# A change to a kernel

A Trainium2 kernel in raw Bass. Each change is traced through the code before it is run; then its result is given, and at the end why.

## The inputs

From the reference program:

~~~python
D_MODEL = 1024
BATCH = 1
SEQ = 1024
DEPTH = 1
PLE_DIM = 256
N_HEADS = 16
N_KV_HEADS = 2
HEAD_DIM = 64
GROUP = N_HEADS // N_KV_HEADS
ATTN_WIDTH = N_HEADS * HEAD_DIM
KV_WIDTH = N_KV_HEADS * HEAD_DIM
CONV_WIDTH = D_MODEL
CONV_KERNEL = 31
WINDOW = 128
BLOCK = 128
ROPE_DIM = HEAD_DIM // 4
ROPE_THETA = 500000.0
N_BRANCH = 2
EPS = 1e-6
MAX_POS_OFFSET = 1024
COL_SIZES = (CONV_WIDTH, CONV_WIDTH, CONV_WIDTH,
             ATTN_WIDTH, KV_WIDTH, KV_WIDTH, ATTN_WIDTH,
             D_MODEL, D_MODEL)
IN_WIDTH = sum(COL_SIZES)
kernel_name = "hybrid_conformer_conv_swa_sink_gated_merge"
_drawn_inputs = setup_inputs
def setup_inputs(seed: int = 0) -> dict:
    key = jax.random.key(seed)
    ks = jax.random.split(key, 20)
    f32 = jnp.float32
    x = jax.random.normal(ks[0], (BATCH, SEQ, D_MODEL), f32)
    p = jax.random.normal(ks[1], (DEPTH, BATCH, SEQ, PLE_DIM), f32)
    offsets = jax.random.randint(ks[2], (BATCH, 1), 0, MAX_POS_OFFSET, dtype=jnp.int32)
    positions = offsets + jnp.arange(SEQ, dtype=jnp.int32)[None, :]
    w_in = jax.random.normal(ks[3], (DEPTH, D_MODEL, IN_WIDTH), f32) * D_MODEL ** -0.5
    ln_pre = 1.0 + 0.05 * jax.random.normal(ks[4], (DEPTH, D_MODEL), f32)
    ln_post = 1.0 + 0.05 * jax.random.normal(ks[5], (DEPTH, D_MODEL), f32)
    w_dw = jax.random.normal(ks[6], (DEPTH, CONV_KERNEL, CONV_WIDTH), f32) * CONV_KERNEL ** -0.5
    b_dw = 0.02 * jax.random.normal(ks[7], (DEPTH, CONV_WIDTH), f32)
    conv_ln_g = 1.0 + 0.05 * jax.random.normal(ks[8], (DEPTH, CONV_WIDTH), f32)
    conv_ln_b = 0.02 * jax.random.normal(ks[9], (DEPTH, CONV_WIDTH), f32)
    w_pw = jax.random.normal(ks[10], (DEPTH, CONV_WIDTH, CONV_WIDTH), f32) * CONV_WIDTH ** -0.5
    sinks = 0.5 * jax.random.normal(ks[11], (DEPTH, N_HEADS), f32)
    w_br_conv = jax.random.normal(ks[12], (DEPTH, CONV_WIDTH, D_MODEL), f32) * CONV_WIDTH ** -0.5
    w_br_attn = jax.random.normal(ks[13], (DEPTH, ATTN_WIDTH, D_MODEL), f32) * ATTN_WIDTH ** -0.5
    w_out = jax.random.normal(ks[14], (DEPTH, D_MODEL, D_MODEL), f32) * D_MODEL ** -0.5
    w_ple_gate = jax.random.normal(ks[15], (DEPTH, D_MODEL, D_MODEL), f32) * D_MODEL ** -0.5
    w_ple_proj = jax.random.normal(ks[16], (DEPTH, PLE_DIM, D_MODEL), f32) * PLE_DIM ** -0.5
    return {"x": x, "p": p, "positions": positions, "w_in": w_in, "ln_pre": ln_pre,
            "ln_post": ln_post, "w_dw": w_dw, "b_dw": b_dw, "conv_ln_g": conv_ln_g,
            "conv_ln_b": conv_ln_b, "w_pw": w_pw, "sinks": sinks, "w_br_conv": w_br_conv,
            "w_br_attn": w_br_attn, "w_out": w_out, "w_ple_gate": w_ple_gate,
            "w_ple_proj": w_ple_proj}
def setup_inputs(seed=0):
    import zlib
    import numpy as np
    out = dict(_drawn_inputs(seed))
    spreads = {}
    factors = {'conv_ln_b': 4.323, 'sinks': 8.0}
    for name, (base, spread) in spreads.items():
        noise = np.random.default_rng([zlib.crc32(name.encode()), seed]).standard_normal(out[name].shape)
        drawn = base * np.exp(spread * noise) if base else spread * noise
        out[name] = __import__('jax').numpy.asarray(drawn.astype(out[name].dtype))
    for name, factor in factors.items():
        out[name] = (out[name] * factor).astype(out[name].dtype)
    return out
~~~

## The kernel

This version passes the check below. Parts that the changes do not touch are left out, as marked.

~~~python
from contextlib import ExitStack
import concourse.bass as bass
from concourse import mybir
F32 = mybir.dt.float32
F32R = mybir.dt.float32r
I32 = mybir.dt.int32
U32 = mybir.dt.uint32
ALU = mybir.AluOpType
ACT = mybir.ActivationFunctionType
AX_X = mybir.AxisListType.X
P = 128
D = 1024
S = 1024
KT = D // P
HALF = 512
PLE_KT = 2
TAPS = 31
PAD = TAPS - 1
HEADS = 16
NB = S // P
HD = 64
SUB = 32
EPS = 1e-6
SCALE = HD ** -0.5
ROT = 16
LAST_PARTS = (slice(0, 128), slice(128, 256), slice(256, 512), slice(512, 768), slice(768, 1024))
NEG = -3.0e38
MAGIC = 12582912.0
TWO_PI = (6.28125, 0.0019350051879882812, 3.0199159819567e-07)
A0 = 0
K_TILE, V_TILE = 32, 33
Q0 = 34
C0 = 42
D0 = 50
E0 = 58
F0 = 66
G0 = 74
H0 = 82
I0 = 98
TILES = 114
WTILES = 98
PLE_STEPS = 2
FIRST = 4 * P
WARM_UP = 12
PLE_FREES = (1, 1, 1, 3, 1, 1, 2, 1)
COL = {name: 8 * j for j, name in enumerate(("ln_pre", "ln_post", "ln_g", "ln_b", "b_dw"))}
COL_TAPS = 40
COL_INV = COL_TAPS + KT * TAPS
COL_SGN = COL_INV + 1
NCOL = COL_SGN + 1
def build(nc, dram):
    with ExitStack() as ctx:
        def sem(name):
            return ctx.enter_context(nc.semaphore(name))
        KB = 1024
        start = (nc.sbuf_base + 31) // 32 * 32
        RA, RB, RC, RD, RE = (start + 32 * KB * j for j in range(5))
        W = start + 160 * KB
        G = W + 24 * KB
        def at(name, shape, dt, offset):
            return nc.alloc_sbuf_tensor_at(name, [P] + shape, dt, offset=offset)
# ... lines 62 to 97 left out
        wout = at("wout", [KT, S], F32, RC)
        x1_hi = at("x1_hi", [KT, S], F32R, RE)
        x1_lo = at("x1_lo", [KT, S], F32R, RD)
        result = at("result", [KT, S], F32, RA)
        ple_all = at("ple_all", [KT, S], F32, RB)
        w_raw = at("w_raw", [2, KT * P], F32, W)
        w_hi = at("w_hi", [2, KT * P], F32R, W + 8 * KB)
        w_lo = at("w_lo", [2, KT * P], F32R, W + 16 * KB)
# ... lines 106 to 136 left out
        psg = ctx.enter_context(nc.psum_tensor("psg", [P, 2, S], F32))
        psb = ctx.enter_context(nc.psum_tensor("psb", [P, 4, HALF], F32))
# ... lines 139 to 152 left out
        w_lo_ready = sem("w_lo_ready")
        tile_done = sem("tile_done")
        ps_free = [sem("ps_free0"), sem("ps_free1")]
# ... lines 156 to 191 left out
        diag_lo_ready = sem("diag_lo_ready")
        centred = sem("centred")
        packed = [sem(f"packed{n}") for n in range(2)]
        unpacked = [sem(f"unpacked{n}") for n in range(2)]
        last_roped = sem("last_roped")
        rope_done = sem("rope_done")
        k_dup = sem("k_dup")
        v_turned = sem("v_turned")
        v_ready = sem("v_ready")
        scores_done = sem("scores_done")
        scores_read = sem("scores_read")
        prev_used = sem("prev_used")
        max_ready = sem("max_ready")
        exp_done = sem("exp_done")
        probs_ready = sem("probs_ready")
        turned = sem("turned")
        pt_masked = sem("pt_masked")
        pt_copied = sem("pt_copied")
        pv_done = sem("pv_done")
        o_ready = sem("o_ready")
        ln_scaled = sem("ln_scaled")
        ln_tanh = sem("ln_tanh")
        ln_full = sem("ln_full")
        out_ready = [sem("out_ready0"), sem("out_ready1")]
        stored = sem("stored")
        XT, XR, PT, WALL, COLS, CONST, POS, SINKS, OUT = (dram[n] for n in (
            "xT", "x_rows", "pT", "weights", "cols", "masks", "positions", "sinks_b", "outT"))
        GATES, PLE = dram["gates"], dram["ple"]
        banks01 = psb[:, 0:2, :].rearrange("p b s -> p (b s)")
        def score_banks(jp):
            return psb[:, 2 * jp:2 * jp + 2, :].rearrange("p b (h k) -> p (b h) k", h=2)
        psg_banks = psg[:].rearrange("p slot (b c) -> p (slot b) c", b=2)
        QUARTER = HALF // 2
        LAST_P = 2 * NB - 1
        def gate_bank(p):
            return psg_banks[:, 3 * (p % 2), :]
        def bank_pair(p):
            return slice(2, 4) if p % 2 or p > LAST_P else slice(0, 2)
        def whole_bank(p):
            return 2 if p % 2 == 0 else 1
        def turn_place(p, side, jp):
            if p == LAST_P:
                return 2 + side, jp * QUARTER
            if side == 0:
                return whole_bank(p), jp * QUARTER
            return bank_pair(p).start + jp, 0
        def four(g, jp):
            return slice(8 * g + 4 * jp, 8 * g + 4 * jp + 4)
        def col(name, k):
            return cols[:, k + COL[name]:k + COL[name] + 1]
        class Chain:
            def __init__(self, eng, s):
                self.eng, self.s, self.base, self.n = eng, s, 0, 0
            def step(self, ins):
                ins.then_inc(self.s, 1)
                self.n += 1
            def wait(self):
                self.eng.wait_ge(self.s, self.base + self.n)
            def enter(self, i, per, first=0):
                self.before, self.per = self.base + self.n, per
                self.base, self.n = (i - first) * per + self.before, 0
            def leave(self, times):
                assert self.n == self.per, (self.n, self.per)
                self.base, self.n = self.before + self.per * times, 0
        def pack_of(j):
            return (0, j + 1) if j < 3 else (1, j - 3)
        def ple_slot(t):
            return (0, 1, None, 0, 1, None, 1, None)[t]
        def ple_freed(t):
            slot = ple_slot(t)
            return ple_free if slot is None else ps_free[slot]
        P_PARTS = [(k, slice(h * HALF, (h + 1) * HALF)) for k in range(PLE_KT) for h in range(2)]
        def x1_beside(m):
            return ((), (0, 1), (2,), (3,), (4,), (5,), (6,), (7,))[m]
        def ple_beside(m):
            return ((), (0,), (1,), (2,), (3,), (4,), (5,), (6, 7))[m]
        def early_gates(m):
            return (2 * m, 2 * m + 1) if m < KT // 2 else ()
        def norm_beside(m):
            return ((0,), (1, 2), (3,), (4, 5), (6,), (7,), (), ())[m]
        block = ctx.enter_context(nc.Block())
        @block.sync
        def _(sp):
            def load_weights(step, slot, need=None):
                if need is not None:
                    sp.wait_ge(w_lo_ready, need)
                sp.dma_start(w_raw[:, slot, :], WALL[:, step, :]).then_inc(w_loaded[slot], 16)
            def spill_ple(t):
                sp.wait_ge(ple_freed(t), (1, 1, 1, 4, 2, 2, 4, 3)[t])
                sp.dma_start(PLE[:, t, :], ple_out[:, t, :]).then_inc(ple_spilled[t], 16)
# ... lines 282 to 307 left out
            def load_tile(t):
                load_weights(t + PLE_STEPS, t % 2, t + 1)
            def pack(j):
                n, c = pack_of(j)
                sp.wait_ge(ps_free[j % 2], (Q0 + j) // 2 + 5)
                for par in range(2):
                    sp.dma_start(packs[n][32 * c + 16 * par:32 * c + 16 * par + ROT, :],
                                 qo[par * HD:par * HD + ROT, j, :]).then_inc(packed[n], 16)
            def unpack(n):
                sp.wait_ge(rope_done, n + 1)
                for j in range(3 * n, 3 * n + 3):
                    c = pack_of(j)[1]
                    for par in range(2):
                        sp.dma_start(qo[par * HD:par * HD + ROT, j, :],
                                     packs[n][32 * c + 16 * par:32 * c + 16 * par + ROT, :]).then_inc(unpacked[n], 16)
# ... lines 323 to 335 left out
            unpack(0)
            for g in range(2):
                for half in range(2):
                    sp.dma_start(kdup[half * HD:half * HD + ROT, g, :], packs[0][ROT * g:ROT * g + ROT, :]).then_inc(k_dup, 16)
            sp.wait_ge(unpacked[0], 96)
            sp.wait_ge(k_dup, 128)
            for j in range(3, 6):
                pack(j)
                load_tile(Q0 + 4 + j)
            unpack(1)
            with sp.Fori(C0 // 2 + 1, H0 // 2) as i:
                for j in range(2):
                    load_weights(i * 2 + (PLE_STEPS + j), j, i * 2 + (j + 1))
            for first, tiles in ((H0, H0), (H0 + KT, H0), (I0, H0 + KT), (I0 + KT, H0 + KT)):
                with sp.Fori(0, KT // 2) as i:
                    for j in range(2):
                        load_weights(i * 2 + (tiles + PLE_STEPS + j), j, i * 2 + (first + j + 1))
            def store(h, m):
                sp.wait_ge(out_ready[h], m + 1)
                sp.dma_start(OUT[:, m, h * HALF:(h + 1) * HALF],
                             result[:, m, h * HALF:(h + 1) * HALF]).then_inc(stored, 16)
            for m in range(KT):
                for early in early_gates(m):
                    store(0, early)
                store(1, m)
            sp.wait_ge(stored, 16 * 2 * KT)
        @block.tensor
        def _(pe):
            def product(slot, rhs_hi, rhs_lo, ready=None, kts=KT, wslot=0, wk=0, halves=(0, 1), beside=None):
                for k in range(kts):
                    if beside is not None:
                        beside(k)
                    if ready is not None:
                        pe.wait_ge(lo_ready, ready + k + 1)
                    passes = ((w_hi, rhs_hi), (w_lo, rhs_hi), (w_hi, rhs_lo))
                    for n, (w, r) in enumerate(passes):
                        for h in halves:
                            mm = nc.tensor.matmul(psg[:, slot, h * HALF:(h + 1) * HALF],
                                                  w[:, wslot, (wk + k) * P:(wk + k + 1) * P],
                                                  r[:, k, h * HALF:(h + 1) * HALF],
                                                  start=(k == 0 and n == 0), stop=(k == kts - 1 and n == 2))
                mm.then_inc(tile_done, 1)
            def first_pair():
                order = [(slot, k) for k in range(KT - 3) for slot in range(2)]
                order += [(slot, k) for slot in range(2) for k in range(KT - 3, KT)]
                for slot, k in order:
                    passes = ((w_hi, h_hi), (w_lo, h_hi), (w_hi, h_lo))
                    if (slot, k) == (1, 0):
                        passes = ((w_hi, h_hi), (w_hi, h_lo), (w_lo, h_hi))
                    if k == 0:
                        pe.wait_ge(w_hi_ready, PLE_STEPS + 1 + slot)
                        pe.wait_ge(ps_free[slot], KT // 2)
                    if slot == 0:
                        pe.wait_ge(hi_ready, k + 1)
                    for n, (w, r) in enumerate(passes):
                        if k == 0 and w is w_lo:
                            pe.wait_ge(w_lo_ready, PLE_STEPS + 1 + slot)
                        if slot == 0 and r is h_lo:
                            pe.wait_ge(lo_ready, k + 1)
# ... lines 395 to 398 left out
                    if k == KT - 1:
                        mm.then_inc(tile_done, 1)
            def tile(a2, j, rhs_hi, rhs_lo, ready=None, halves=(0, 1), beside=None):
                pe.wait_ge(w_lo_ready, a2 * 2 + (j + PLE_STEPS + 1))
                pe.wait_ge(ps_free[j], a2 + 4)
                product(j, rhs_hi, rhs_lo, ready, wslot=j, halves=halves, beside=beside)
            def pairs(first, last, rhs_hi, rhs_lo, ready=None, halves=(0, 1)):
                with pe.Fori(first // 2, last // 2) as i:
                    tile(i, 0, rhs_hi, rhs_lo, ready, halves)
                    tile(i, 1, rhs_hi, rhs_lo, None, halves)
            def late_pair(first, rhs_hi, rhs_lo, ready, half):
# ... lines 410 to 412 left out
                for slot, k in order:
                    if k == 0:
                        pe.wait_ge(w_lo_ready, first + slot + PLE_STEPS + 1)
                        pe.wait_ge(ps_free[slot], first // 2 + 4)
                    if slot == 0:
# ... lines 418 to 421 left out
                    if k == KT - 1:
                        mm.then_inc(tile_done, 1)
            def norm_pair(first, rhs_hi, rhs_lo, ready, half, h):
                blocks = (range(NB // 2), range(NB // 2, NB))[h]
                def sum_squares(k):
                    if k == 6:
                        mean_square(sq_used, (h + 1) * KT, blocks)
                def roots(k):
                    if k == 3:
                        broadcast((h + 4,), (h,), diag_hi, diag_hi[:, NB // 2:])
                tile(first // 2, 0, rhs_hi, rhs_lo, ready, (half,), sum_squares)
                tile(first // 2, 1, rhs_hi, rhs_lo, None, (half,), roots)
            def mean_square(ready, count, blocks=range(NB), bank=2):
                pe.wait_ge(ready, count)
                for c in blocks:
                    mm = nc.tensor.matmul(psb[:, bank, c:c + 1], sums[:, c * P:(c + 1) * P], ones[:, 0:1].bitcast(F32),
                                          start=True, stop=True)
                mm.then_inc(msq_done, 1)
            def broadcast(counts, banks=(0, 1), hi=diag_hi, lo=diag_lo):
                for h, (n, bank) in enumerate(zip(counts, banks)):
                    for part, (source, ready) in enumerate(((hi, diag_ready), (lo, diag_lo_ready))):
                        pe.wait_ge(ready, n)
                        dg = source[:].rearrange("p c q -> p (c q)")
                        mm = nc.tensor.matmul(psb[:, bank, :], ones[:], dg[:, h * HALF:(h + 1) * HALF],
                                              start=(part == 0), stop=(part == 1))
                mm.then_inc(bcast_done, 1)
            def ple_pass(t, k, n, h):
                slot = ple_slot(t)
                cols_k = slice((k * 4 + t % 4) * P, (k * 4 + t % 4 + 1) * P)
                w, r = ((wp_hi, p_hi), (wp_lo, p_hi), (wp_hi, p_lo))[n]
                out = psb[:, 2 + h, :] if slot is None else psg[:, slot, h * HALF:(h + 1) * HALF]
                mm = nc.tensor.matmul(out, w[:, t // 4, cols_k], r[:, k, h * HALF:(h + 1) * HALF],
                                      start=(k == 0 and n == 0), stop=(k == PLE_KT - 1 and n == 2))
                if (k, n, h) == (PLE_KT - 1, 2, 1):
                    mm.then_inc(tile_done, 1)
            def ple_step(t, k):
                for n in range(3):
                    for h in range(2):
                        ple_pass(t, k, n, h)
            def ple_tile(t):
                for k in range(PLE_KT):
                    ple_step(t, k)
# ... lines 464 to 496 left out
            def turn_values(k):
                if k != 1:
                    return
                pe.wait_ge(ps_free[1], 4 + V_TILE // 2 + 1)
                for c in range(NB):
                    mm = nc.tensor.transpose(psb[:, 2 + c // 4, (c % 4) * P:(c % 4 + 1) * P], v_t[:, c * P:(c + 1) * P], ident[:])
                mm.then_inc(v_turned, 1)
# ... lines 504 to 556 left out
            def half_evicted(p):
                n, h = divmod(p, 2)
                if h == 0:
                    pe.wait_ge(half_free, n + 1)
                else:
                    pe.wait_ge(ps_free[n % 2], (C0 + n) // 2 + 5)
            def out_of(p, side, par):
                return psg_banks[par * HD:(par + 1) * HD, bank_pair(p + 1).start + side, QUARTER:HALF]
            def heads_of(turned_rows, par):
                return turned_rows.rearrange("p (jp par j) q -> p par jp (j q)", jp=2, par=2)[:, par]
            def outputs(p):
# ... lines 568 to 582 left out
                for side in range(2):
                    for par in range(2):
                        mm = nc.tensor.matmul(out_of(p, side, par), vmix[:, n, gs], heads_of(pt_all[:, side], par),
                                              start=(n == 0), stop=True)
                mm.then_inc(pv_done, 1)
            def attention(p):
                n, h = divmod(p, 2)
# ... lines 590 to 596 left out
                if h == 0:
                    pe.wait_ge(w_lo_ready, t + PLE_STEPS + 1)
                if n == 0:
                    pe.wait_ge(ps_free[h], C0 // 2 + 4)
# ... lines 601 to 604 left out
                for k in range(KT):
# ... lines 606 to 610 left out
                    for m, (w, r) in enumerate(((w_hi, h_hi), (w_lo, h_hi), (w_hi, h_lo))):
                        mm = nc.tensor.matmul(gate_bank(p), w[:, t % 2, k * P:(k + 1) * P], r[:, k, half],
                                              start=(k == 0 and m == 0), stop=(k == KT - 1 and m == 2))
                mm.then_inc((half_done, tile_done)[h], 1)
            for p in range(2 * NB):
                attention(p)
            def attention_end(k):
                if k == 1:
                    outputs(LAST_P - 1)
                elif k == 2:
                    turn(LAST_P)
                elif k == 5:
                    outputs(LAST_P)
            def conv_mean(k):
                if k != 1:
                    return
                pe.wait_ge(sums_hi_ready, 1)
                pe.wait_ge(sums_lo_ready, 1)
                for part, source in enumerate((sums_hi[:], sums_lo[:])):
                    for h in range(2):
                        mm = nc.tensor.matmul(psb[:, h, :], ones[:], source[:, h * HALF:(h + 1) * HALF],
                                              start=(part == 0), stop=(part == 1))
                mm.then_inc(mean_done, 1)
            pe.wait_ge(half_free, NB)
            pe.wait_ge(pt_copied, 2 * LAST_P)
            pe.wait_ge(o_ready, LAST_P - 1)
            tile(D0 // 2, 0, h_hi, h_lo, beside=attention_end)
            pe.wait_ge(o_ready, 2 * NB)
            tile(D0 // 2, 1, h_hi, h_lo, beside=conv_mean)
            pairs(D0 + 2, D0 + 6, h_hi, h_lo)
            tile(D0 // 2 + 3, 0, h_hi, h_lo, beside=lambda k: mean_square(var_summed, KT + 1) if k == 1 else None)
            tile(D0 // 2 + 3, 1, h_hi, h_lo, beside=lambda k: broadcast((3, 3), hi=diag_ln_hi, lo=diag_ln_lo) if k == 1 else None)
            pairs(E0, F0, o_hi, o_lo, KT)
            pairs(F0, G0, c_hi, c_lo, 2 * KT)
            pairs(G0, H0, y_hi, y_lo, 3 * KT)
            late_pair(H0, m_hi, m_lo, 4 * KT, 0)
            pairs(H0 + 2, H0 + KT, m_hi, m_lo, None, (0,))
            H1, I1 = H0 + KT, I0 + KT
            norm_pair(H1, m_hi, m_lo, None, 1, 0)
            pairs(H1 + 2, I0, m_hi, m_lo, None, (1,))
            norm_pair(I0, x1_hi, x1_lo, 5 * KT, 0, 1)
            pairs(I0 + 2, I1, x1_hi, x1_lo, None, (0,))
            pairs(I1, TILES, x1_hi, x1_lo, 6 * KT, (1,))
        @block.gpsimd
        def _(pool):
            own = Chain(pool, pool_own)
            nc.gpsimd.memset(ones[:].bitcast(F32), 1.0).then_inc(init_done, 1)
            own.step(nc.gpsimd.memset(expo[:], -0.5))
            pool.wait_ge(ones_rounded, 1)
            own.wait()
            own.step(nc.gpsimd.tensor_tensor(rstd[:], ones[:, 0:NB].bitcast(F32), expo[:], ALU.pow))
            nc.gpsimd.memset(sums[:], 0.0).then_inc(csum_done, 1)
            def rsqrt(n, c=slice(0, NB)):
                pool.wait_ge(msq_ready, n)
                own.wait()
                nc.gpsimd.tensor_tensor(rstd[:, c], mean_sq[:, c], expo[:, c], ALU.pow).then_inc(rstd_ready, 1)
            rsqrt(1, slice(0, NB // 2))
            rsqrt(2, slice(NB // 2, NB))
            pool.wait_ge(sin_ready, 1)
            own.step(nc.gpsimd.tensor_tensor(cos_t[:], v_t[:], v_t[:], ALU.mult))
            own.wait()
            nc.gpsimd.tensor_scalar(cos_t[:], cos_t[:], -2.0, 1.0, ALU.mult, ALU.add).then_inc(trig_ready, 1)
            nc.gpsimd.tensor_scalar(sin_t[:], sin_t[:], cols[:, COL_SGN:COL_SGN + 1], None, ALU.mult).then_inc(trig_ready, 1)
            pool.wait_ge(mean_done, 1)
            nc.gpsimd.memset(sums[:], 0.0).then_inc(var_summed, 1)
            rsqrt(3)
            rsqrt(4, slice(0, NB // 2))
            rsqrt(5, slice(NB // 2, NB))
        @block.scalar
        def _(act):
            def settled():
                act.nop(nofuse=True)
            def high(a2, j):
                act.wait_ge(w_loaded[j % 2], (a2 + j // 2) * 16 + 16)
                act.wait_ge(tile_done, a2 * 2 + (j + KT - 1))
                nc.scalar.activation(w_hi[:, j % 2, :], w_raw[:, j % 2, :], ACT.Copy).then_inc(w_hi_ready, 1)
            def product_done(a2, j):
                act.wait_ge(tile_done, a2 * 2 + (j + KT + 1))
            def read_out(a2, j):
                act.wait_ge(ps_free[j], a2 + 5)
            def split_high(dst, k, src, scale=1.0):
                settled()
                nc.scalar.activation(dst[:, k, :], src, ACT.Copy, scale=scale).then_inc(hi_ready, 1)
            def spill(dst, slot):
                act.dma_start(dst, ring[:, slot, :]).then_inc(spilled[slot], 16)
            act.wait_ge(w_first_loaded, 16)
            nc.scalar.activation(wp_hi[:, 0, 0:FIRST], wp_raw[:, 0, 0:FIRST], ACT.Copy).then_inc(w_first_hi, 1)
            for n, (k, part) in enumerate(P_PARTS):
# ... lines 699 to 701 left out
                act.wait_ge(p_loaded[min(n, 2)], 16)
                nc.scalar.activation(p_hi[:, k, part], p_raw[:, k, part], ACT.Copy).then_inc(p_hi_ready, 1)
            def read_ple(t):
                slot = ple_slot(t)
                src = psb[:, 2:4, :].rearrange("p b s -> p (b s)") if slot is None else psg[:, slot, :]
                act.wait_ge(tile_done, t + 1)
                nc.scalar.activation(ple_out[:, t, :], src, ACT.Copy).then_inc(ple_freed(t), PLE_FREES[t])
            def square_rows(c):
                act.wait_ge(row_loaded[c], 16)
                nc.scalar.activation(x_rows[:, c, :], x_rows[:, c, :], ACT.Square,
                                     accum_out=sq_sums[:, c:c + 1]).then_inc(rows_squared, 1)
            def first_high(j):
                act.wait_ge(w_loaded[j], 16)
                nc.scalar.activation(w_hi[:, j, :], w_raw[:, j, :], ACT.Copy).then_inc(w_hi_ready, 1)
            def h_high(k):
                act.wait_ge(full_ready, k + 1)
                split_high(h_hi, k, conv[:, k, :])
# ... lines 719 to 766 left out
            def query_pair(i, conv_over=False):
                for j in range(2):
                    high(i + Q0 // 2, j + 1)
                    product_done(i + Q0 // 2, j)
                    if conv_over:
                        act.wait_ge(conv_done, KT + 1)
                    settled()
                    nc.scalar.activation(qo[:, i * 2 + j, :], psg[:, j, :], ACT.Copy).then_inc(ps_free[j], 1)
# ... lines 775 to 785 left out
            def copy_turned(p):
                act.wait_ge(turned, p + 1)
                act.wait_ge(pv_done, p)
                if p == LAST_P:
                    for side in range(2):
                        nc.scalar.activation(pt_all[:, side].rearrange("p h q -> p (h q)"), psg_banks[:, 2 + side, :],
                                             ACT.Copy).then_inc(pt_copied, 1)
                    return
                nc.scalar.activation(pt_all[:, 0].rearrange("p h q -> p (h q)"), psg_banks[:, whole_bank(p), :],
                                     ACT.Copy).then_inc(pt_copied, 1)
                nc.scalar.activation(pt_all[:, 1].rearrange("p (jp h) q -> p jp (h q)", jp=2),
                                     psg_banks[:, bank_pair(p), 0:QUARTER], ACT.Copy).then_inc(pt_copied, 1)
# ... lines 798 to 811 left out
            def copy_outputs(p):
                n, g = divmod(p, 2)
                act.wait_ge(pv_done, p + 1)
                if p < LAST_P - 1:
                    act.wait_ge(turned, p + 2)
                nc.scalar.activation(qo[:, 4 * g:4 * g + 4, n * P:(n + 1) * P].rearrange("p m (b q) -> p b m q", b=2),
                                     psg_banks[:, bank_pair(p + 1), QUARTER:HALF].rearrange("p b (m q) -> p b m q", m=4), ACT.Copy).then_inc(o_ready, 1)
# ... lines 819 to 831 left out
            def spill_gate(n):
                act.wait_ge(gated, 2 * n + 2)
                spill(GATES[:, n + KT, :], n % 2)
            def next_high(p):
                n, h = divmod(p, 2)
                if h == 1:
                    high((C0 + n) // 2, n % 2 + 2)
# ... lines 839 to 863 left out
            def square_conv(c):
                act.wait_ge(centred, c + 1)
                if c >= 2:
                    act.wait_ge(var_summed, c)
                nc.scalar.activation(ring[:, c % 2, :], conv[:, c, :], ACT.Square).then_inc(sq_made, 1)
# ... lines 869 to 879 left out
            def load_gate(r, slot, a2):
                act.wait_ge(ps_free[slot], a2 + 4)
                act.dma_start(ring[:, slot, :], GATES[:, r, :]).then_inc(gate_loaded[slot], 16)
            def norm_tanh(k):
                act.wait_ge(ln_scaled, k + 1)
                if k >= 2:
                    act.wait_ge(ln_full, k - 1)
                nc.scalar.activation((tanh_t, work)[k % 2][:], conv[:, k, :], ACT.Tanh, bias=half_b[:, k:k + 1],
                                     scale=half_g[:, k:k + 1]).then_inc(ln_tanh, 1)
            def c_high(k):
                act.wait_ge(ln_full, k + 1)
                split_high(c_hi, k, conv[:, k, :], 0.5)
            act.wait_ge(bcast_done, 2)
            for m in range(KT):
                a2, j = (E0 + m) // 2, m % 2
                load_gate(m, j, a2)
                if m == 0:
                    act.wait_ge(tile_done, E0 + KT)
                for k in norm_beside(m):
                    norm_tanh(k)
# ... lines 900 to 920 left out
            def x_back(h, k):
                act.dma_start(x_ring[:, k % 4, :], XT[:, k, h * HALF:(h + 1) * HALF]).then_inc(x_again[k % 4], 16)
            for k in range(4):
                x_back(0, k)
            def w_out_rows(a2, j, m, h):
                half = slice(h * HALF, (h + 1) * HALF)
                settled()
                nc.scalar.activation(wout[:, m, half], psg[:, j, half], ACT.Copy)
                act.wait_ge(sq_used, m + h * KT)
                nc.scalar.activation(square[:], psg[:, j, half], ACT.Square).then_inc(ps_free[j], 1)
            def w_out_tile(a2, j, m, h):
                product_done(a2, j)
                w_out_rows(a2, j, m, h)
                high(a2, j + 2)
            def x1_high(h, k):
                half = slice(h * HALF, (h + 1) * HALF)
                act.wait_ge(full_ready, (3 + h) * KT + k + 1)
                nc.scalar.activation(x1_hi[:, k, half], wout[:, k, half], ACT.Copy).then_inc(hi_ready, 1)
                if (h, k) < (1, KT - 4):
                    x_back(h + (k + 4) // KT, (k + 4) % KT)
            def gate_tile(a2, j, m, h, more=True):
                half = slice(h * HALF, (h + 1) * HALF)
                product_done(a2, j)
                nc.scalar.activation(result[:, m, half], psg[:, j, half], ACT.Tanh, scale=0.5).then_inc(ps_free[j], 1)
                if more:
                    high(a2, j + 2)
            with act.Fori(0, KT // 2) as i:
                for j in range(2):
                    product_done(i + H0 // 2, j)
                    high(i + H0 // 2, j + 2)
                    w_out_rows(i + H0 // 2, j, i * 2 + j, 0)
            for m in range(KT):
                for k in x1_beside(m):
                    x1_high(0, k)
                w_out_tile((H0 + KT + m) // 2, m % 2, m, 1)
            for m in range(KT):
                for k in x1_beside(m):
                    x1_high(1, k)
                gate_tile((I0 + m) // 2, m % 2, m, 0)
                for k in ple_beside(m):
                    act.dma_start(ple_all[:, k, :], PLE[:, k, :]).then_inc(ple_loaded, 16)
            with act.Fori(0, KT // 2 - 1) as i:
                for j in range(2):
                    gate_tile(i + (I0 + KT) // 2, j, i * 2 + j, 1)
            gate_tile(TILES // 2 - 1, 0, KT - 2, 1, more=False)
            gate_tile(TILES // 2 - 1, 1, KT - 1, 1, more=False)
        @block.vector
        def _(dve):
            own = Chain(dve, vec)
            stt = nc.vector.scalar_tensor_tensor
            def product_done(a2, j):
                dve.wait_ge(tile_done, a2 * 2 + (j + KT + 1))
            def low(step, slot):
                dve.wait_ge(w_hi_ready, step + 1)
                nc.vector.tensor_tensor(w_lo[:, slot, :], w_raw[:, slot, :], w_hi[:, slot, :].bitcast(F32),
                                        ALU.subtract).then_inc(w_lo_ready, 1)
            def tile_low(t):
                low(t + PLE_STEPS, t % 2)
            def split_low(dst, hi, k, src, count, scale=1.0):
                dve.wait_ge(hi_ready, count)
                stt(dst[:, k, :], src, scale, hi[:, k, :].bitcast(F32), ALU.mult, ALU.subtract).then_inc(lo_ready, 1)
            def variance(n, c=slice(0, NB)):
                dve.wait_ge(msq_done, n - 2)
                nc.vector.tensor_scalar(mean_sq[:, c], psb[:, 2, c], 1.0 / D, EPS, ALU.mult, ALU.add).then_inc(msq_ready, 1)
            def variance_of_rows(c):
                dve.wait_ge(rows_squared, c.stop)
                nc.vector.tensor_scalar(mean_sq[:, c], sq_sums[:, c], 1.0 / D, EPS, ALU.mult, ALU.add).then_inc(msq_ready, 1)
            def diagonal(n, c=slice(0, NB), hi=diag_hi, lo=diag_lo, at=0):
                k = c.stop - c.start
                dve.wait_ge(rstd_ready, n)
                def scaled(into, factors, ready):
                    nc.vector.tensor_tensor(into[:, at:at + k, :], ident[:].rearrange("p (a q) -> p a q", a=1).to_broadcast([P, k, P]),
                                            factors[:, c].rearrange("p (c a) -> p c a", a=1).to_broadcast([P, k, P]),
                                            ALU.mult).then_inc(ready, 1)
                own.step(nc.vector.tensor_copy(rstd_hi[:, c], rstd[:, c]))
                scaled(hi, rstd, diag_ready)
                own.wait()
                own.step(nc.vector.tensor_tensor(rstd_lo[:, c], rstd[:, c], rstd_hi[:, c].bitcast(F32), ALU.subtract))
                own.wait()
                scaled(lo, rstd_lo, diag_lo_ready)
            dve.wait_ge(init_done, 1)
# ... lines 1002 to 1005 left out
            for n, (k, part) in enumerate(P_PARTS):
                if n == 2:
                    dve.wait_ge(w_hi_ready, 1)
                    nc.vector.tensor_tensor(wp_lo[:, 0, FIRST:], wp_raw[:, 0, FIRST:], wp_hi[:, 0, FIRST:].bitcast(F32),
                                            ALU.subtract).then_inc(w_lo_ready, 1)
                dve.wait_ge(p_hi_ready, n + 1)
                nc.vector.tensor_tensor(p_lo[:, k, part], p_raw[:, k, part], p_hi[:, k, part].bitcast(F32),
                                        ALU.subtract).then_inc(p_lo_ready, 1)
            def read_ple(t):
                slot = ple_slot(t)
                src = psb[:, 2:4, :].rearrange("p b s -> p (b s)") if slot is None else psg[:, slot, :]
                dve.wait_ge(tile_done, t + 1)
                nc.vector.tensor_copy(ple_out[:, t, :], src).then_inc(ple_freed(t), PLE_FREES[t])
            read_ple(0)
            read_ple(1)
            dve.wait_ge(w_hi_ready, 2)
            nc.vector.tensor_tensor(wp_lo[:, 1, :], wp_raw[:, 1, :], wp_hi[:, 1, :].bitcast(F32),
                                    ALU.subtract).then_inc(w_lo_ready, 1)
            read_ple(2)
            first, second = slice(0, NB // 2), slice(NB // 2, NB)
# ... lines 1026 to 1035 left out
            def norm_column(k):
                dve.wait_ge(x_loaded[k], 16)
                stt(conv[:, k, :], conv[:, k, :], col("ln_pre", k), banks01, ALU.mult, ALU.mult).then_inc(full_ready, 1)
            def low_column(k):
                dve.wait_ge(ple_spilled[k], 16)
                split_low(h_lo, h_hi, k, conv[:, k, :], k + 1)
# ... lines 1042 to 1073 left out
            def conv_input(i):
                product_done(i * 2, 1)
                dve.wait_ge(ps_free[0], i * 2 + 5)
                if i >= 2:
                    dve.wait_ge(conv_done, i)
                stt(u[i % 2][:, PAD:], tanh_t[:], 1.0, psg[:, 1, :], ALU.add, ALU.mult).then_inc(ps_free[1], 1)
            def add_to_mean(i):
                dve.wait_ge(conv_done, i + 2)
                dve.wait_ge(csum_done, i + 1)
                nc.vector.tensor_tensor(sums[:], sums[:], conv[:, i, :], ALU.add).then_inc(csum_done, 1)
            def conv_steps():
                for i in range(KT):
                    def tap(j):
                        return cols[:, COL_TAPS + i * TAPS + j:COL_TAPS + i * TAPS + j + 1]
# ... lines 1088 to 1107 left out
            def taps(n):
                for _ in range(n):
                    next(steps, None)
# ... lines 1111 to 1116 left out
            def rope(n, rows, columns, loaded):
                t, rotated = packs[n][0:rows, columns], rtmp[0:rows, columns]
                dve.wait_ge(packed[n], loaded)
                dve.wait_ge(trig_ready, 2)
                dve.nop(nofuse=True)
                own.step(nc.vector.stream_shuffle(rotated, t, swap))
                own.wait()
                own.step(nc.vector.tensor_tensor(rotated, rotated, sin_t[0:rows, columns], ALU.mult))
                own.step(nc.vector.tensor_tensor(t, t, cos_t[0:rows, columns], ALU.mult))
                own.wait()
                nc.vector.tensor_tensor(t, t, rotated, ALU.add).then_inc(rope_done, 1)
# ... lines 1128 to 1153 left out
            def heads(ap, n):
                return ap.rearrange("p (a q) -> p a q", a=1).to_broadcast([P, n, P])
# ... lines 1156 to 1169 left out
            def with_sinks(p):
                g8 = slice(8 * (p % 2), 8 * (p % 2) + 8)
                own.wait()
                own.step(stt(smax[:, g8], smax[:, g8], SCALE, sinks[:, g8], ALU.mult, ALU.max))
                own.wait()
                own.step(nc.vector.tensor_scalar(nmax[:, g8], smax[:, g8], -1.0, None, ALU.mult))
                own.wait()
                nc.vector.tensor_tensor(esink[:, g8], sinks[:, g8], smax[:, g8], ALU.subtract).then_inc(max_ready, 1)
# ... lines 1178 to 1191 left out
            def mask_turned(p, side):
                if p < 2:
                    return
                rows = slice(side * HD, side * HD + HD)
                dve.wait_ge(pt_copied, 2 * p + 1 + side)
                dve.wait_ge(pv_done, p)
                nc.vector.tensor_tensor(pt_prev[rows], pt_all[rows, side],
                                        mixed[rows, rows].rearrange("p (a q) -> p a q", a=1).to_broadcast([HD, HEADS // 2, HD]),
                                        ALU.mult).then_inc(pt_masked, 1)
            def gate_half(p):
                n, h = divmod(p, 2)
                half = slice(h * HALF, (h + 1) * HALF)
                dve.wait_ge(tanh_ready, p + 1)
                dve.wait_ge(spilled[n % 2], (n // 2) * 16 + 16 * 8)
                if h == 0:
                    dve.wait_ge(half_free, n + 1)
                else:
                    dve.wait_ge(ps_free[n % 2], (C0 + n) // 2 + 5)
                stt(ring[:, n % 2, half], tanh_t[:, half], 1.0, gate_val[:], ALU.add, ALU.mult).then_inc(gated, 1)
            def value_steps(first, last):
                dve.wait_ge(v_ready, 4)
                upper_half, lower_half = slice(0, HD), slice(HD, P)
                mid = min(last, NB - 2)
                nc.vector.tensor_tensor(vstep[upper_half, first:last, :], vmix[upper_half, first:last, :],
                                        vmix[upper_half, first + 1:last + 1, :], ALU.subtract).then_inc(vstep_ready, 1)
                nc.vector.tensor_tensor(vstep[lower_half, first:mid, :], vmix[lower_half, first + 2:mid + 2, :],
                                        vmix[lower_half, first + 1:mid + 1, :], ALU.subtract).then_inc(vstep_ready, 1)
                if last == NB - 1:
                    nc.vector.tensor_tensor(vstep[lower_half, NB - 2, :], v_last[lower_half], vmix[lower_half, NB - 1, :],
                                            ALU.subtract).then_inc(vstep_ready, 1)
# ... lines 1222 to 1256 left out
            def centre(c):
                dve.wait_ge(mean_done, 1)
                stt(conv[:, c, :], banks01, -1.0 / D, conv[:, c, :], ALU.mult, ALU.add).then_inc(centred, 1)
            def add_to_variance(c):
                dve.wait_ge(sq_made, c + 1)
                dve.wait_ge(var_summed, c + 1)
                nc.vector.tensor_tensor(sums[:], sums[:], ring[:, c % 2, :], ALU.add).then_inc(var_summed, 1)
# ... lines 1264 to 1281 left out
            def norm_scale(k):
                dve.wait_ge(bcast_done, 2)
                nc.vector.tensor_tensor(conv[:, k, :], conv[:, k, :], banks01, ALU.mult).then_inc(ln_scaled, 1)
            def norm_finish(k):
                dve.wait_ge(ln_tanh, k + 1)
                own.step(nc.vector.tensor_scalar(conv[:, k, :], conv[:, k, :], col("ln_g", k), col("ln_b", k), ALU.mult, ALU.add))
                own.wait()
                stt(conv[:, k, :], (tanh_t, work)[k % 2][:], 1.0, conv[:, k, :], ALU.add, ALU.mult).then_inc(ln_full, 1)
            def c_low(k):
                split_low(c_lo, c_hi, k, conv[:, k, :], k + (2 * KT + 1), 0.5)
            def gate(a2, j, r):
                product_done(a2, j)
                dve.wait_ge(gate_loaded[j], r * 16)
# ... lines 1295 to 1309 left out
            with dve.Fori(0, KT // 2) as i:
                for j in range(2):
                    m = i * 2 + j
                    gate(i + F0 // 2, j, i + 5)
                    dve.wait_ge(lo_ready, m + 3 * KT)
                    nc.vector.tensor_tensor(work[:], psg[:, j, :], ring[:, j, :], ALU.mult).then_inc(ps_free[j], 1)
                    low(i * 2 + (j + F0 + 2 + PLE_STEPS), j)
                    split_low(y_lo, y_hi, m, work[:], m + (3 * KT + 1), 0.5)
            with dve.Fori(0, KT // 2) as i:
                for j in range(2):
                    m = i * 2 + j
                    gate(i + G0 // 2, j, i + 9)
                    dve.wait_ge(full_ready, m + 2 * KT)
                    stt(work[:], ring[:, j, :], 1.0, psg[:, j, :], ALU.add, ALU.mult).then_inc(ps_free[j], 1)
                    dve.wait_ge(ps_free[j], i + (G0 // 2 + 5))
                    nc.vector.tensor_tensor(merged[:, m, :], merged[:, m, :], work[:], ALU.add).then_inc(full_ready, 1)
                    low(i * 2 + (j + G0 + 2 + PLE_STEPS), j)
                    split_low(m_lo, m_hi, m, merged[:, m, :], m + (4 * KT + 1), 0.5)
            own.step(nc.vector.memset(sums[:], 0.0))
            own.wait()
            def add_square(a2, j, m, h):
                half = slice(h * HALF, (h + 1) * HALF)
                dve.wait_ge(ps_free[j], a2 + 5)
                dve.wait_ge(sq_used, m + h * KT)
                nc.vector.tensor_tensor(sums[:, half], sums[:, half], square[:], ALU.add).then_inc(sq_used, 1)
            def x1_full(h, k):
                half = slice(h * HALF, (h + 1) * HALF)
                dve.wait_ge(bcast_done, 3 + h)
                own.step(stt(wout[:, k, half], wout[:, k, half], col("ln_post", k), psb[:, h, :], ALU.mult, ALU.mult))
                own.wait()
                dve.wait_ge(x_again[k % 4], 16 * (2 * h + k // 4 + 1))
                nc.vector.tensor_tensor(wout[:, k, half], wout[:, k, half], x_ring[:, k % 4, :], ALU.add).then_inc(full_ready, 1)
            def x1_low(h, k):
                half = slice(h * HALF, (h + 1) * HALF)
                dve.wait_ge(hi_ready, (5 + h) * KT + k + 1)
                nc.vector.tensor_tensor(x1_lo[:, k, half], wout[:, k, half], x1_hi[:, k, half].bitcast(F32),
                                        ALU.subtract).then_inc(lo_ready, 1)
            def some_x1(h, m):
                for k in x1_beside(m):
                    x1_full(h, k)
                for k in x1_beside(m):
                    x1_low(h, k)
            def gate_tiles(h, ms):
                half = slice(h * HALF, (h + 1) * HALF)
                for m in ms:
                    dve.wait_ge(ps_free[m % 2], (I0 + h * KT + m) // 2 + 5)
                    own.step(stt(result[:, m, half], result[:, m, half], 1.0, ple_all[:, m, half], ALU.add, ALU.mult))
                own.wait()
                for m in ms:
                    stt(result[:, m, half], result[:, m, half], 0.5, wout[:, m, half], ALU.mult, ALU.add).then_inc(out_ready[h], 1)
            with dve.Fori(0, KT // 2) as i:
                for j in range(2):
                    low(i * 2 + (j + H0 + 2 + PLE_STEPS), j)
                    add_square(i + H0 // 2, j, i * 2 + j, 0)
            for m in range(KT):
                if m == 0:
                    variance(4, slice(0, NB // 2))
                    diagonal(4, slice(0, NB // 2), lo=diag_hi[:, NB // 2:])
                some_x1(0, m)
                add_square((H0 + KT + m) // 2, m % 2, m, 1)
                tile_low(H0 + KT + m + 2)
            for m in range(KT):
                if m == 0:
                    variance(5, slice(NB // 2, NB))
                    diagonal(5, slice(NB // 2, NB), lo=diag_hi[:, NB // 2:])
                some_x1(1, m)
                tile_low(I0 + m + 2)
            dve.wait_ge(ple_loaded, 16 * KT)
            for m in range(KT):
                if m < KT - 2:
                    tile_low(I0 + KT + m + 2)
                if early_gates(m):
                    gate_tiles(0, early_gates(m))
                gate_tiles(1, (m,))
SHAPES = {"xT": [P, KT, S], "x_rows": [P, NB, D], "pT": [P, PLE_KT, S], "weights": [P, PLE_STEPS + WTILES, KT * P], "cols": [P, NCOL],
          "masks": [P, 3, P], "positions": [P, S], "sinks_b": [P, HEADS]}
def kernel(x, p, positions, w_in, ln_pre, ln_post, w_dw, b_dw, conv_ln_g, conv_ln_b,
           w_pw, sinks, w_br_conv, w_br_attn, w_out, w_ple_gate, w_ple_proj):
    import numpy as np
    import concourse.bacc as bacc
    from concourse.bass_utils import run_bass_kernel_spmd
    def k_major(w):
        k, n = w.shape
        return w.reshape(k // P, P, n // P, P).transpose(1, 2, 0, 3).reshape(P, n // P, (k // P) * P)
    w_in = k_major(np.asarray(w_in)[0])
    val, glu, cgate, q, k, v, agate, gconv, gattn = np.split(w_in, np.cumsum([8, 8, 8, 8, 1, 1, 8, 8]), axis=1)
    first = np.stack([glu, val, gconv, gattn], axis=2).reshape(P, 4 * KT, KT * P)
    ple = k_major(np.asarray(w_ple_proj)[0]).reshape(P, PLE_STEPS, 4, PLE_KT, P).transpose(0, 1, 3, 2, 4).reshape(P, PLE_STEPS, KT * P)
    weights = np.concatenate([ple, first, k, v, q, cgate, agate] +
                             [k_major(np.asarray(w)[0]) for w in (w_br_attn, w_pw, w_br_conv, w_out, w_ple_gate)], axis=1)
    per_tile = lambda a: np.asarray(a)[0].reshape(KT, P).T
    taps = np.asarray(w_dw)[0].reshape(TAPS, KT, P).transpose(2, 1, 0).reshape(P, KT * TAPS)
    dim = np.arange(P) % ROT
    inv = (500000.0 ** (-(dim % 8) / 8.0)).astype(np.float32)
    sgn = np.where(dim < 8, -1.0, 1.0).astype(np.float32)
    cols = np.concatenate([per_tile(a) for a in (ln_pre, ln_post, conv_ln_g, conv_ln_b, b_dw)] +
                          [taps, inv[:, None], sgn[:, None]], axis=1)
    part, free = np.arange(P)[:, None], np.arange(P)[None, :]
    masks = np.stack([part == free, np.where(part < HD, part > free, part <= free), free > part], axis=1).astype(np.float32)
    order = [2 * (4 * g + 2 * jp + j2) + par for g in range(2) for jp in range(2) for par in range(2) for j2 in range(2)]
    arrays = {
        "xT": np.asarray(x)[0].T.reshape(KT, P, S).transpose(1, 0, 2),
        "x_rows": np.asarray(x)[0].reshape(NB, P, D).transpose(1, 0, 2),
        "pT": np.asarray(p)[0, 0].T.reshape(PLE_KT, P, S).transpose(1, 0, 2),
        "weights": weights, "cols": cols, "masks": masks,
        "positions": np.broadcast_to(np.asarray(positions), (P, S)),
        "sinks_b": np.broadcast_to(np.asarray(sinks)[0][order], (P, HEADS)),
    }
    arrays = {n: np.ascontiguousarray(a) for n, a in arrays.items()}
    nc = bacc.Bacc("TRN2", target_bir_lowering=False, num_devices=1)
    dram = {n: nc.dram_tensor(n, SHAPES[n], mybir.dt.from_np(a.dtype), kind="ExternalInput").ap() for n, a in arrays.items()}
    dram["gates"] = nc.dram_tensor("gates", [P, 3 * KT, S], F32, kind="Internal").ap()
    dram["ple"] = nc.dram_tensor("ple", [P, KT, S], F32, kind="Internal").ap()
    dram["outT"] = nc.dram_tensor("outT", [P, KT, S], F32, kind="ExternalOutput").ap()
    build(nc, dram)
    r = run_bass_kernel_spmd(nc, [arrays], core_ids=[0])
    out = r.results[0]["outT"]
    return out.transpose(1, 0, 2).reshape(D, S).T[None]
~~~

## The check

Each version is built for the chip and then run in the instruction-level simulator with its race detector on. The run must end, and the outputs must be finite and agree with the reference within bounds. A version can fail by a data race, a semaphore race, a deadlock, NaN or inf, wrong values, a read of memory that it has not written, or a refusal by the build. The simulator fills memory that was never written with NaN and refuses most reads of bytes that still belong to an earlier tile. The race detector takes semaphore waits and drains, with what follows from them, as order. Queue order serves between TensorE's matmuls and transposes, except in the row-tile case below; on another engine it does not order a compute instruction's write after an earlier compute instruction's read, whatever the distance. It also counts as data races, when nothing orders them, two engines on one PSUM bank and 32-partition quadrant, reads included; two matmuls from different row tiles of one tiling mode into one bank and quadrant; and two Pool instructions in which different Q7 cores both read or both write the same 16 partitions, the cores being counted from each operand's start partition. A wait on an engine's compute instruction covers its earlier compute instructions. Most reads of SBUF or PSUM bytes last written under another tensor's name are refused, padding included.

## Change 1, to the kernel above

~~~diff
--- before.py
+++ after.py
@@ -23,6 +23,7 @@
 EPS = 1e-6
 SCALE = HD ** -0.5
 ROT = 16
+END_PARTS = (slice(512, 768), slice(768, 1024))
 LAST_PARTS = (slice(0, 128), slice(128, 256), slice(256, 512), slice(512, 768), slice(768, 1024))
 NEG = -3.0e38
 MAGIC = 12582912.0
@@ -213,6 +214,8 @@
         ln_tanh = sem("ln_tanh")
         ln_full = sem("ln_full")
         out_ready = [sem("out_ready0"), sem("out_ready1")]
+        end_done = sem("end_done")
+        end_tanh = sem("end_tanh")
         stored = sem("stored")
         XT, XR, PT, WALL, COLS, CONST, POS, SINKS, OUT = (dram[n] for n in (
             "xT", "x_rows", "pT", "weights", "cols", "masks", "positions", "sinks_b", "outT"))
@@ -357,8 +360,12 @@
             for m in range(KT):
                 for early in early_gates(m):
                     store(0, early)
-                store(1, m)
-            sp.wait_ge(stored, 16 * 2 * KT)
+                if m < KT - 1:
+                    store(1, m)
+            for n, part in enumerate(END_PARTS):
+                sp.wait_ge(out_ready[1], KT + n)
+                sp.dma_start(OUT[:, KT - 1, part], result[:, KT - 1, part]).then_inc(stored, 16)
+            sp.wait_ge(stored, 16 * (2 * KT + 1))
         @block.tensor
         def _(pe):
             def product(slot, rhs_hi, rhs_lo, ready=None, kts=KT, wslot=0, wk=0, halves=(0, 1), beside=None):
@@ -650,7 +657,16 @@
             pairs(H1 + 2, I0, m_hi, m_lo, None, (1,))
             norm_pair(I0, x1_hi, x1_lo, 5 * KT, 0, 1)
             pairs(I0 + 2, I1, x1_hi, x1_lo, None, (0,))
-            pairs(I1, TILES, x1_hi, x1_lo, 6 * KT, (1,))
+            pairs(I1, TILES - 2, x1_hi, x1_lo, 6 * KT, (1,))
+            tile(TILES // 2 - 1, 0, x1_hi, x1_lo, None, (1,))
+            pe.wait_ge(w_lo_ready, TILES + PLE_STEPS)
+            pe.wait_ge(ps_free[1], TILES // 2 + 3)
+            for part, done in zip(END_PARTS, (end_done, tile_done)):
+                for k in range(KT):
+                    for n, (w, r) in enumerate(((w_hi, x1_hi), (w_lo, x1_hi), (w_hi, x1_lo))):
+                        mm = nc.tensor.matmul(psg[:, 1, part], w[:, 1, k * P:(k + 1) * P], r[:, k, part],
+                                              start=(k == 0 and n == 0), stop=(k == KT - 1 and n == 2))
+                mm.then_inc(done, 1)
         @block.gpsimd
         def _(pool):
             own = Chain(pool, pool_own)
@@ -963,7 +979,10 @@
                 for j in range(2):
                     gate_tile(i + (I0 + KT) // 2, j, i * 2 + j, 1)
             gate_tile(TILES // 2 - 1, 0, KT - 2, 1, more=False)
-            gate_tile(TILES // 2 - 1, 1, KT - 1, 1, more=False)
+            act.wait_ge(end_done, 1)
+            nc.scalar.activation(result[:, KT - 1, END_PARTS[0]], psg[:, 1, END_PARTS[0]], ACT.Tanh, scale=0.5).then_inc(end_tanh, 1)
+            product_done(TILES // 2 - 1, 1)
+            nc.scalar.activation(result[:, KT - 1, END_PARTS[1]], psg[:, 1, END_PARTS[1]], ACT.Tanh, scale=0.5).then_inc(end_tanh, 1)
         @block.vector
         def _(dve):
             own = Chain(dve, vec)
@@ -1380,7 +1399,14 @@
                     tile_low(I0 + KT + m + 2)
                 if early_gates(m):
                     gate_tiles(0, early_gates(m))
-                gate_tiles(1, (m,))
+                if m < KT - 1:
+                    gate_tiles(1, (m,))
+            for n, part in enumerate(END_PARTS):
+                dve.wait_ge(end_tanh, n + 1)
+                own.step(stt(result[:, KT - 1, part], result[:, KT - 1, part], 1.0, ple_all[:, KT - 1, part], ALU.add, ALU.mult))
+                own.wait()
+                stt(result[:, KT - 1, part], result[:, KT - 1, part], 0.5, wout[:, KT - 1, part],
+                    ALU.mult, ALU.add).then_inc(out_ready[1], 1)
 SHAPES = {"xT": [P, KT, S], "x_rows": [P, NB, D], "pT": [P, PLE_KT, S], "weights": [P, PLE_STEPS + WTILES, KT * P], "cols": [P, NCOL],
           "masks": [P, 3, P], "positions": [P, S], "sinks_b": [P, HEADS]}
 def kernel(x, p, positions, w_in, ln_pre, ln_post, w_dw, b_dw, conv_ln_g, conv_ln_b,
~~~

### Trace

1. The hunks in order:
 - Constants: adds `END_PARTS`, columns 512:768 and 768:1024.
 - Semaphores: adds `end_done` and `end_tanh`.
 - Sync: `store(1, m)` now covers m = 0..6. Two quarter stores of `result[:, 7, part]` wait on `out_ready[1]`, and the final wait on `stored` becomes 16 * 17.
 - Tensor: `pairs(I1, TILES - 2, ...)`, then `tile(56, 0, ...)`, then a hand-written tile 113 in slot 1. It has two accumulation groups, into `psg[:, 1, 512:768]` (increments `end_done`) and `psg[:, 1, 768:1024]` (increments `tile_done`).
 - Scalar: the last `gate_tile` becomes two Tanh activations reading those two column ranges. Each increments `end_tanh`, and the last `ps_free[1]` increment goes.
 - Vector: `gate_tiles(1, (7,))` becomes two quarter passes that wait on `end_tanh` and increment `out_ready[1]`.

2. Tensor loop bounds. I0 = 98, I1 = 106, TILES = 114. `pairs(106, 112, ...)` gives `pe.Fori(53, 56)`: trips 53, 54 and 55 make tiles 106 to 111. `tile(56, 0, ..., None, (1,))` makes tile 112 and the hand-written block makes tile 113. None is missed or made twice. Tile 112 has `ready` None, but trip 53 already waited `lo_ready` up to 6*8+8 = 56 for all eight k of this half, so `x1_hi` and `x1_lo` are complete.

3. Waits of tile 113. The old `tile(56, 1)` would wait `w_lo_ready` for 56*2 + (1+2+1) = 116 and `ps_free[1]` for 60. The new lines wait `TILES + PLE_STEPS` = 116 and `TILES // 2 + 3` = 60. Both counts are the same. `w_hi` slot 1 is covered because `low` waits `w_hi_ready` before it increments `w_lo_ready`.

4. Value of `tile_done`. Eight PLE tiles plus 114 tiles make 122. Scalar's `product_done(56, 1)` waits for 112 + 1 + 8 + 1 = 122. Only the second group of tile 113 increments `tile_done`, so 122 is met exactly when that group completes. The first group increments `end_done` to 1, and Scalar waits `end_done` for 1. Both waits can be met.

5. Accumulation inside slot 1. Each group runs k = 0..7 and three passes, 24 matmuls of 256 columns, with `start` on the first. The second group's `start` clears the `has_written` bits over the whole 2 KiB bank, by the Trainium skill's PSUM page. Does that spoil the first group? The first group has already issued all 24 matmuls. PSUM writes land in issue order and only the bits are cleared, so its sums remain. The values are sound.

6. Bank of each range. `psg` is `[P, 2, S]` F32, 8 KiB per partition, four banks; `psg_banks` views it so. Slot 1 starts at byte 4096. Columns 512:768 are bytes 6144 to 7168, and columns 768:1024 are bytes 7168 to 8192. Bank 3 of the tensor is bytes 6144 to 8192, so both parts of `END_PARTS` lie in that one bank. `psb` takes the other 8 KiB, so the two tensors fill the 16 KiB and both are whole numbers of banks.

7. Can Scalar read the bank while TensorE writes it? Scalar's lines are `act.wait_ge(end_done, 1)` and then the Tanh on `psg[:, 1, END_PARTS[0]]`. The semaphore rises when matmul 24 of the first group completes. TensorE goes straight to `for part, done in zip(...)`, second trip: `nc.tensor.matmul(psg[:, 1, part], ...)`. No `pe.wait_ge` stands between `mm.then_inc(done, 1)` of the first trip and the matmuls of the second. TensorE never waits on `end_tanh` anywhere, and its last wait is `ps_free[1]` for 60, met before the first group. In the other direction, Scalar waits for `tile_done` 122 only after issuing the first Tanh. So 24 matmul writes on bank 3, all four quadrants (output of 128 partitions), stand unordered against one Scalar read of bank 3, all four quadrants.

8. Do disjoint columns rescue it? The PSUM page says a collision goes by bank × quadrant and not by address: a TensorE write with a ScalarE read on one bank and quadrant raises the error even at disjoint columns. The check also counts two engines on one bank and quadrant. The other direction of ordering is absent too, so no schedule supplies it. In time, the second group lasts 24 matmuls of 256 columns, each about 100 ns warm. The Tanh starts soon after `end_done`, within that stretch. The overlap is actual and not merely unproved.

9. The former code in the same place: `product` for the last tile had halves (1,), and the activation waited for its single `tile_done`. TensorE had nothing more to write there, so the bank was quiet during the read. The change removes that property. Elsewhere, for example tiles 112 and 113 themselves, the slots differ: slot 0 half 1 is bank 1 and slot 1 half 1 is bank 3. The Tanh for tile 112 therefore does not meet tile 113's writes.

10. Vector tail. `gate_tiles(1, (m,))` runs m = 0..6; m = 6 waits `ps_free[0]` for 112//2 + 5 = 61, which tile 112's Tanh still supplies. The dropped `ps_free[1]` increment to 61 had the removed m = 7 call as its waiter, and no other printed line needs it. The new passes wait `end_tanh` 1 and 2, incremented by one engine in order. `own.step` then `own.wait()` separates the in-place product from the next `stt`. `ple_all` is covered by `dve.wait_ge(ple_loaded, 16 * KT)`. `wout[:, 7, ...]` was finished in `x1_full(1, 7)`, whose `full_ready` increment led to `x1_high` and back through `hi_ready` in `x1_low`.

11. Stores. `out_ready[1]` reaches 7 from m = 0..6, then 8 and 9. Sync waits `KT + n` = 8 and 9, so each quarter is final when stored. `stored` gets 8 early stores, 7 stores of half 1 and 2 quarters, 17 in all, against the final wait of 16 * (2*8+1) = 272. There is no deadlock. Shared increments do not matter, since only the full total is waited for.

12. Legality. F32R operands with 256 output columns fit a bank, and ScalarE may read PSUM and write SBUF in fp32. The two added semaphores do not visibly approach the 256 on the core, of which some are reserved. The left-out lines concern earlier phases and do not touch the tail traced here.

13. Weighing. Counts, values, stores and operand kinds all close. One fault stands: the first Tanh reads `psg` bank 3 while the second group's matmuls write the same bank and quadrants with no wait between them. Nothing earlier in the run is altered. The forecast is that the race detector reports a PSUM bank conflict between TensorE and ScalarE at the end of the kernel.

Verdict before the run: it fails with a data race (chance of passing: 3 in 100).

### Result

The version failed with a data race.

~~~text
PsumBankConflict: PSUM bank conflict (core 0): Activation READ(psg) and the earlier PE WRITE(psg) both use PSUM bank 3, partitions 0-31, and nothing orders them: the earlier instruction is PE instruction #5711 and engine Activation is only synchronized with PE instructions through #5692.
Prior Instruction I-3680 :  PE Matmult out=[dt.float32@psg_set+1792:[[2048, 128], [1, 256]]] in=[dt.float32r@x1_hi_88_set+6912:[[8192, 128], [1, 256]], dt.float32r@w_hi_93_set+1792:[[2048, 128], [1, 128]]] start_tensor_calc=False stop_tensor_calc=False tile_size=(128, 128) tile_position=(0, 0) 
Current Instruction I-4942 : ACT Activation wait:S[end_done]>=1 out=[dt.float32@result_90_set+7680:[[8192, 128], [1, 256]]] in=[dt.float32@psg_set+1536:[[2048, 128], [1, 256]], 0, 0.5, 0] func=ActivationFunctionType.Tanh  update:S[end_tanh]++1
~~~

## Trying a fix

Step 7 found this. Scalar's read at `psg_set+1536` follows `end_done`, PE #5692; PE #5711, writing `psg_set+1792`, is the second group's nineteenth matmul. `psg[:, 1, part]` keeps both quarters in bank 3. A repair needs separate banks: half 0 of slot 1, bank 2, is idle.

~~~diff
--- before.py
+++ after.py
@@ -25,4 +25,5 @@
 ROT = 16
 END_PARTS = (slice(512, 768), slice(768, 1024))
+END_PLACES = (slice(0, 256), slice(768, 1024))
 LAST_PARTS = (slice(0, 128), slice(128, 256), slice(256, 512), slice(512, 768), slice(768, 1024))
 NEG = -3.0e38
@@ -662,8 +663,8 @@
             pe.wait_ge(w_lo_ready, TILES + PLE_STEPS)
             pe.wait_ge(ps_free[1], TILES // 2 + 3)
-            for part, done in zip(END_PARTS, (end_done, tile_done)):
+            for part, place, done in zip(END_PARTS, END_PLACES, (end_done, tile_done)):
                 for k in range(KT):
                     for n, (w, r) in enumerate(((w_hi, x1_hi), (w_lo, x1_hi), (w_hi, x1_lo))):
-                        mm = nc.tensor.matmul(psg[:, 1, part], w[:, 1, k * P:(k + 1) * P], r[:, k, part],
+                        mm = nc.tensor.matmul(psg[:, 1, place], w[:, 1, k * P:(k + 1) * P], r[:, k, part],
                                               start=(k == 0 and n == 0), stop=(k == KT - 1 and n == 2))
                 mm.then_inc(done, 1)
@@ -981,7 +982,7 @@
             gate_tile(TILES // 2 - 1, 0, KT - 2, 1, more=False)
             act.wait_ge(end_done, 1)
-            nc.scalar.activation(result[:, KT - 1, END_PARTS[0]], psg[:, 1, END_PARTS[0]], ACT.Tanh, scale=0.5).then_inc(end_tanh, 1)
+            nc.scalar.activation(result[:, KT - 1, END_PARTS[0]], psg[:, 1, END_PLACES[0]], ACT.Tanh, scale=0.5).then_inc(end_tanh, 1)
             product_done(TILES // 2 - 1, 1)
-            nc.scalar.activation(result[:, KT - 1, END_PARTS[1]], psg[:, 1, END_PARTS[1]], ACT.Tanh, scale=0.5).then_inc(end_tanh, 1)
+            nc.scalar.activation(result[:, KT - 1, END_PARTS[1]], psg[:, 1, END_PLACES[1]], ACT.Tanh, scale=0.5).then_inc(end_tanh, 1)
         @block.vector
         def _(dve):
~~~

The first Tanh now reads bank 2 while the second group writes bank 3, so no bank is shared. The new risk is an earlier reader of bank 2, last used by tile 105; `ps_free[1]` at 60 comes from tile 111's Tanh, later on Scalar, and covers it. Tile 112 stays in bank 1. No count or allocation changes, and the rest of the tail traced sound, so a pass is expected. Chance of passing: 94 in 100.

The patched version passed the check.

The pass confirms that the five edits together remove the conflict and leave the run free of any further fault that the check reports; the patched version was not run on a chip. The patch cures the fault. It moves the first group to bank 2 and adds no wait, so the second group may still run beside the first Tanh. It gives up only the idleness of bank 2 there. No printed line needs the same mending. Separate banks were not the only repair, as the try put it: a wait by TensorE for `end_tanh` at 1 before the second group would also order the two accesses, but it would give up the overlap with the first Tanh.

## Why change 1 failed

The deciding rule is the Trainium skill's, on its PSUM page, and the check's: TensorE and ScalarE may not use one bank and 32-partition quadrant at once, even at disjoint columns. Before the change, the last tile's Tanh waited for its only `tile_done`, raised after its last matmul.

A run on a chip would go wrong when the accesses overlap, which 24 trailing matmuls make likely (not run): the page reports `PSUM_COLLISION` and wrong read data.

The trace in hindsight. The forecast was right, and steps 6, 7 and 8 decided it. Step 8's claim that the overlap is actual rests on estimated timing; the message shows only a missing order. The trace named no second fault, and the pass of the patched version showed none. Step 4's total of 122 and step 12's remark on the left-out lines rest partly on lines that are not printed; the conflict itself does not.

To carry over. When one PSUM tile is split so that one engine reads the first part while another writes the second, compute each part's byte range, bank and 32-partition quadrants; disjoint columns of one bank and quadrant still conflict unless a wait orders the two accesses.
